# A change to a kernel

A Trainium2 kernel in Tile. Each change is traced through the code before it is run; then its result is given, and at the end why.

## The inputs

From the reference program:

~~~python
D_MODEL = 1024
BATCH = 1
SEQ = 1024
DEPTH = 2
GRID_W = 64
CTX_LEN = 256
HEAD_DIM = 64
ROPE_THETA = 10000.0
NORM_EPS = 1e-6
Q_BLOCK = 128
D_FF = 4 * D_MODEL
N_MOD = 6
MIX_HALF = D_MODEL // 2
GLA_HEADS = 4
GLA_DV = MIX_HALF // GLA_HEADS
GLA_DK = GLA_DV // 2
GLA_RANK = 16
GLA_NORMALIZER = 16.0
GLA_CHUNK = 64
GLA_QK = GLA_HEADS * GLA_DK
GLA_V = GLA_HEADS * GLA_DV
GQA_HEADS = MIX_HALF // HEAD_DIM
GQA_KV_HEADS = 2
HY_CH = MIX_HALF
HY_ORDER = 2
HY_SHORT = 3
HY_BANDS = 16
HY_EMB = 2 * HY_BANDS + 1
HY_FFN = 64
HY_TARGET = 1e-2
HY_FAST_PCT = 0.3
HY_SLOW_PCT = 1.5
HY_COLS = (HY_ORDER + 1) * HY_CH
DIFF_HEADS = MIX_HALF // (2 * HEAD_DIM)
DIFF_QK = DIFF_HEADS * 2 * HEAD_DIM
DIFF_V = DIFF_HEADS * 2 * HEAD_DIM
EVEN_COLS = 2 * GLA_QK + 2 * GLA_V + 2 * GLA_RANK + (GQA_HEADS + 2 * GQA_KV_HEADS) * HEAD_DIM
EVEN_MIX = GLA_V + GQA_HEADS * HEAD_DIM
ODD_COLS = HY_COLS + 2 * DIFF_QK + DIFF_V
ODD_MIX = HY_CH + DIFF_V
~~~

The reference program's inputs, by name, type and shape:

~~~text
x: float32 [1, 1024, 1024]
c: float32 [1, 1024]
ctx: float32 [1, 256, 1024]
c_ctx: float32 [1024]
w_ada: float32 [2, 1024, 6144]
b_ada: float32 [2, 6144]
norm_g: float32 [2, 4, 1024]
w_mlp_in: float32 [2, 1024, 4096]
w_mlp_out: float32 [2, 4096, 1024]
ev_w_in: float32 [1, 1024, 2336]
ev_w_lr: float32 [1, 2, 16, 256]
ev_b_lr: float32 [1, 2, 256]
ev_gla_g: float32 [1, 128]
ev_qk_g: float32 [1, 2, 64]
ev_w_out: float32 [1, 1024, 1024]
od_w_in: float32 [1, 1024, 3072]
od_conv_w: float32 [1, 3, 1536]
od_conv_b: float32 [1, 1536]
od_f_w1: float32 [1, 33, 64]
od_f_b1: float32 [1, 64]
od_f_w2: float32 [1, 64, 64]
od_f_b2: float32 [1, 64]
od_f_w3: float32 [1, 64, 2048]
od_hy_bias: float32 [1, 2, 512]
od_lam: float32 [1, 4, 64]
od_diff_g: float32 [1, 128]
od_w_out: float32 [1, 1024, 1024]
~~~

## The kernel

This version passes the check below. Parts that the changes do not touch are left out, as marked.

~~~python
from contextlib import ExitStack
import math
import concourse.bass as bass
import concourse.tile as tile
from concourse import mybir
from concourse._compat import with_exitstack
F32 = mybir.dt.float32
FR = mybir.dt.float32r
U32 = mybir.dt.uint32
ACTF = mybir.ActivationFunctionType
ALU = mybir.AluOpType
AX = mybir.AxisListType
PSUM = bass.MemoryType.PSUM
DRAM = bass.MemoryType.DRAM
D = 1024
# ... lines 16 to 18 left out
NC_T = 2
NX_T = 8
NT = NC_T + NX_T
# ... lines 22 to 26 left out
def f(ap):
    return ap.bitcast(F32)
def setup(g, stack, tc, ins):
# ... lines 30 to 34 left out
    g.small = stack.enter_context(tc.tile_pool(name="small", bufs=4))
    g.dram = stack.enter_context(tc.tile_pool(name="dscr", bufs=1, space=DRAM))
# ... lines 37 to 53 left out
    nc.scalar.activation(e, cc, ACTF.Exp, scale=-1.0)
    nc.vector.tensor_scalar(e, e, 1.0, None, op0=ALU.add)
    nc.vector.reciprocal(e, e)
    nc.vector.tensor_tensor(g.sc, cc.rearrange("p s k -> p k s"), e.rearrange("p s k -> p k s"), op=ALU.mult)
def banks(g, st, name, **bufs):
    g.ps = st.enter_context(g.tc.tile_pool(name=name, bufs=1, space=PSUM, reuse_waits="tile"))
    g.ps_bufs = bufs
def psa(g, shape, dt=F32, name="pa", tag="tr"):
    return g.ps.tile(shape, dt, name=name, tag=tag, bufs=g.ps_bufs[tag])
def psb(g, name="pb"):
    return psa(g, [128, 1024], name=name, tag="pb")
def split(g, hi, lo, src):
    g.nc.scalar.activation(hi, src, ACTF.Copy)
    g.nc.vector.tensor_tensor(lo, src, f(hi), op=ALU.subtract)
def mm3(g, out, terms):
    nc = g.nc
    n = len(terms)
    for i, (ah, al, bh, bl) in enumerate(terms):
# ... lines 72 to 74 left out
def rstd(g, ss, n, dim):
    nc = g.nc
    t = g.small.tile([128, 4, n], F32, name="rs_t", tag=f"rs{n}")
    v, y, a, r = t[:, 0, :], t[:, 1, :], t[:, 2, :], t[:, 3, :]
    nc.vector.tensor_scalar(v, ss, 1.0 / dim, EPS, op0=ALU.mult, op1=ALU.add)
    nc.scalar.activation(y, v, ACTF.Ln)
    nc.scalar.activation(y, y, ACTF.Exp, scale=-0.5)
    nc.vector.scalar_tensor_tensor(a, v, -0.5, y, op0=ALU.mult, op1=ALU.mult)
    nc.vector.tensor_tensor(a, a, y, op=ALU.mult)
    nc.vector.scalar_tensor_tensor(r, a, 1.5, y, op0=ALU.add, op1=ALU.mult)
    return r
MODS = {2: ("G", 1), 3: ("B", None), 4: ("A", 2), 5: ("G", 3), 0: ("B", None), 1: ("A", 0)}
def pipelined(items):
    live = []
    items = iter(items)
    while True:
        item = next(items, None)
        if item is not None:
            live.append([list(item), ()])
        if not live:
            return
        for it in reversed(live):
            it[1] = it[0].pop(0)(*it[1])
        live = [it for it in live if it[0]]
        yield
def mod_rows(g, pool, layer, j, ps, n, tag="ada_row"):
    nc = g.nc
    kind, grow = MODS[j]
    b = pool.tile([2, D], F32, name="ada_b", tag=tag, bufs=3)
    nc.sync.dma_start(out=b[0:n], in_=g.i["b_ada"][layer:layer + 1, j * D:(j + 1) * D].partition_broadcast(n))
    r = pool.tile([2, D], F32, name="ada_r", tag=tag, bufs=3)
    nc.vector.tensor_tensor(r[0:n], ps[0:n], b[0:n], op=ALU.add)
    if grow is not None:
        gr = pool.tile([2, D], F32, name="ada_g", tag=tag, bufs=3)
        nc.sync.dma_start(out=gr[0:n], in_=g.i["norm_g"][layer, grow:grow + 1, :].partition_broadcast(n))
        if kind == "A":
            nc.vector.scalar_tensor_tensor(r[0:n], r[0:n], 1.0, gr[0:n], op0=ALU.add, op1=ALU.mult)
        else:
            nc.vector.tensor_tensor(r[0:n], r[0:n], gr[0:n], op=ALU.mult)
    if kind == "G":
        m = g.dram.tile([n, D], F32, name=f"mods{layer}{j}")
        nc.sync.dma_start(out=m, in_=r[0:n])
        g.mods[layer, j] = m
        return
    ps = psa(g, [128, KT, 2], name="ada_t", tag="pb")
    for k in range(KT):
        nc.tensor.transpose(ps[:, k, 0:n], r[0:n, k * 128:(k + 1) * 128], g.ident[0:n, 0:n])
    c = g.const.tile([128, KT, 2], F32, name=f"cols{layer}{j}")
    nc.scalar.copy(c[:, :, 0:n], ps[:, :, 0:n])
    g.cols_of[layer, j] = c
def w_ada(g, layer, j, kt):
    return g.i["w_ada"][layer, kt * 128:(kt + 1) * 128, j * D:(j + 1) * D]
def ada_first(g, pool):
    nc = g.nc
    for j in (1, 0):
        ps = psb(g, "ada_ps")
        for kt in range(KT):
            w = g.wt.tile([128, D], F32, name="w_ada", tag=("whi", "wlo")[kt % 2])
# ... lines 133 to 136 left out
        mod_rows(g, pool, 0, j, ps, 2, "tmp")
def ada_rest(g, pool, chunks, bufs=3):
    nc = g.nc
    for layer, j in chunks:
        n = 2 if layer == 0 or j < 2 else 1
        acc = [pool.tile([128, D], F32, name="ada_acc", tag="ada_acc", bufs=2) for _ in range(n)]
        for kt in range(KT):
            w = pool.tile([128, D], F32, name="w_ada", tag="w_ada", bufs=bufs)
            nc.sync.dma_start(out=w, in_=w_ada(g, layer, j, kt))
            for s in range(n):
                if kt == 0:
                    nc.vector.tensor_scalar(acc[s], w, g.sc[:, 0, s:s + 1], None, op0=ALU.mult)
                else:
                    nc.vector.scalar_tensor_tensor(acc[s], w, g.sc[:, kt, s:s + 1], acc[s], op0=ALU.mult, op1=ALU.add)
            yield
        ps = psb(g, "ada_ps")
        for s in range(n):
            hi = pool.tile([128, D], FR, name="ada_hi", tag="ada_hi")
            lo = pool.tile([128, D], FR, name="ada_lo", tag="ada_lo")
            nc.scalar.activation(hi, acc[s], ACTF.Copy)
            nc.gpsimd.tensor_tensor(lo, acc[s], f(hi), op=ALU.subtract)
            for h in range(2):
                sl = slice(h * 512, h * 512 + 512)
                for w, x in enumerate((hi, lo)):
                    nc.tensor.matmul(ps[0:n, sl], g.cols[:, s, 0:n], x[:, sl],
                                     start=(s == 0 and w == 0), stop=(s == n - 1 and w == 1))
        mod_rows(g, pool, layer, j, ps, n)
        yield
def mod(g, pool, layer, j, streams, name="mod", **kw):
    out = []
    for s in streams:
        o = pool.tile([128, D], F32, name=name, **kw)
        g.nc.sync.dma_start(out=o, in_=g.mods[layer, j][s:s + 1, :].partition_broadcast(128))
        out.append(o)
    return out
def weave(main, *others):
    due = [0.0] * len(others)
    for _ in main:
        for i, (gen, rate) in enumerate(others):
            due[i] += rate
            while due[i] >= 1.0:
                due[i] -= 1.0
                next(gen, None)
# ... lines 180 to 190 stand in the diff
        self.x = []
        for i in range(2):
            hi = pool.tile([128, KT, 512], FR, name="ftx_hi", tag="ftx_hi", bufs=2)
            lo = pool.tile([128, KT, 512], FR, name="ftx_lo", tag="ftx_lo", bufs=2)
            self.x.append((hi, lo))
    def dst(self, t, k0, nk):
        if t < NC_T:
            sl = slice(t * 128, t * 128 + 128)
            return self.c[:, k0:k0 + nk, 0, sl], self.c[:, k0:k0 + nk, 1, sl]
        hi, lo = self.x[(t - NC_T) // 4]
        sl = slice((t - NC_T) % 4 * 128, (t - NC_T) % 4 * 128 + 128)
        return hi[:, k0:k0 + nk, sl], lo[:, k0:k0 + nk, sl]
    def lhs(self, t, kt):
        if t < NC_T:
            sl = slice(t * 128, t * 128 + 128)
            return self.c[:, kt, 0, sl], self.c[:, kt, 1, sl]
        hi, lo = self.x[(t - NC_T) // 4]
        sl = slice((t - NC_T) % 4 * 128, (t - NC_T) % 4 * 128 + 128)
        return hi[:, kt, sl], lo[:, kt, sl]
def to_feat(g, ft, t, src, k0=0, nk=KT):
    nc = g.nc
    for q in range(0, nk, 4):
        ps = psa(g, [128, 4, 128], name="tr_ps")
        for k in range(4):
            nc.tensor.transpose(ps[:, k, :], src[:, (q + k) * 128:(q + k + 1) * 128], g.ident)
        hi, lo = ft.dst(t, k0 + q, 4)
        split(g, hi, lo, ps)
def to_feat_mod(g, pool, ft, t, h, layer, j, bufs=2):
    nc = g.nc
    s = 1 if t < NC_T else 0
    a, b = g.cols_of[layer, j + 1], g.cols_of[layer, j]
    for q in range(0, KT, 4):
        ps = psa(g, [128, 4, 128], name="tr_ps")
        for k in range(4):
            nc.tensor.transpose(ps[:, k, :], h[:, (q + k) * 128:(q + k + 1) * 128], g.ident)
        hi, lo = ft.dst(t, q, 4)
        m = pool.tile([128, 4, 128], F32, name="tfm", tag="tfm", bufs=bufs)
        for k in range(4):
            ak, bk = a[:, q + k, s:s + 1], b[:, q + k, s:s + 1]
            if k % 2:
                nc.scalar.activation(m[:, k, :], ps[:, k, :], ACTF.Identity, bias=bk, scale=ak)
            else:
                nc.vector.tensor_scalar(m[:, k, :], ps[:, k, :], ak, bk, op0=ALU.mult, op1=ALU.add)
        split(g, hi, lo, m)
def w_tiles(g, w, pieces, n):
    nc = g.nc
    out = []
    for k2 in range(KT // 2):
# ... lines 239 to 245 left out
        hi = g.wt.tile([128, 2, n], FR, name="w_hi", tag="whi")
        lo = g.wt.tile([128, 2, n], FR, name="w_lo", tag="wlo")
        split(g, hi, lo, raw)
        for k in range(2):
            out.append((hi[:, k, :], lo[:, k, :]))
    return out
def start(t, stages):
    return (lambda: stages[0](t),) + stages[1:]
def proj(g, ft, w, blocks):
    wts = {}
    lag = max(len(b[2]) for b in blocks)
    def product(i, n, t):
        if i not in wts:
            wts[i] = w_tiles(g, w, blocks[i][0], n)
        ps = psa(g, [128, 512], name="pj_ps", tag="ac")
        mm3(g, ps[:, 0:n], [ft.lhs(t, kt) + wts[i][kt] for kt in range(KT)])
        return t, ps[:, 0:n]
    for i, (pieces, tiles, before, after) in enumerate(blocks):
        n = sum(p[1] for p in pieces)
        for t in tiles:
            first = before or (lambda t: (t,),) * lag
            mm = (lambda t, i=i, n=n: product(i, n, t),)
            yield start(t, first + mm + after)
def x_rows(ap, t):
# ... lines 270 to 272 left out
    if t < NC_T:
        return c[t * 128:(t + 1) * 128, :]
    return x[(t - NC_T) * 128:(t - NC_T + 1) * 128, :]
# ... lines 276 to 280 left out
def in_proj0(g, ftp):
    nc = g.nc
    src = (g.i["ctx"][0], g.i["x"][0])
    g.p0 = [g.dram.tile([128, GQA_Q], F32, name=f"p0_{t}") for t in range(NT)]
    g.gq = [g.dram.tile([128, 8, 128], F32, name=f"gq_{t}") for t in range(NT)]
    g.gk = g.dram.tile([128, 4, NT * 128], F32, name="gk")
    g.gv = g.dram.tile([128, NT, 256], F32, name="gv")
    w = g.i["ev_w_in"][0]
    ft = FeatT(g, ftp, True)
    with ExitStack() as st:
        stg = st.enter_context(g.tc.tile_pool(name="ip_stg", bufs=3, reuse_waits="tile"))
        pr = st.enter_context(g.tc.tile_pool(name="ip_pr", bufs=1, reuse_waits="tile"))
        gq = pr.tile([128, 64], F32, name="gq_gq")
        gk = pr.tile([128, 64], F32, name="gq_gk")
        nc.sync.dma_start(out=gq, in_=g.i["ev_qk_g"][0, 0:1, :].partition_broadcast(128))
        nc.sync.dma_start(out=gk, in_=g.i["ev_qk_g"][0, 1:2, :].partition_broadcast(128))
        tabs = rope_tables(g, pr, "tq")
        def head_prep(src, nh, t, gain):
            r = head_rstd(g, pr, src, nh, 64)
            nc.vector.tensor_tensor(src, src, r.unsqueeze(2).to_broadcast([128, nh, 64]), op=ALU.mult)
            nc.gpsimd.tensor_tensor(src, src, gain.unsqueeze(1).to_broadcast([128, nh, 64]), op=ALU.mult)
            if t < NC_T:
                return src
            return rope(g, pr, src, nh, tabs[0][:, t - NC_T, :], tabs[1][:, t - NC_T, :])
        def keep(c0):
            def go(t, ps):
                st = stg.tile([128, 512], F32, name="stg", tag="stg")
                nc.scalar.copy(st, ps)
                nc.scalar.dma_start(out=g.p0[t][:, c0:c0 + 512], in_=st)
            return go,
        def prep_kv(t, ps):
# ... lines 312 to 314 left out
            vs = pr.tile([128, 2, 2, 64], FR, name="v_st", tag="v_st")
            split(g, vs[:, :, 0, :], vs[:, :, 1, :], st[:, 160:288].rearrange("p (h d) -> p h d", d=64))
            nc.sync.dma_start(out=g.gv[:, t, :], in_=f(vs).rearrange("p h w d -> p (h w d)"))
            o = head_prep(st[:, 32:160].rearrange("p (h d) -> p h d", d=64), 2, t, gk)
            ks = pr.tile([128, 2, 2, 2, 64], FR, name="k_st", tag="x_st", bufs=2)
            for h in range(2):
                split(g, ks[:, h, 0], ks[:, h, 1], o[:, h:h + 1, :].to_broadcast([128, 2, 64]))
            return t, ks
        def turn_kv(t, ks):
            ps = psa(g, [128, 4, 128], FR, name="kt_ps")
            to_heads(g, ps, lambda i: ks[:, i // 2, i % 2].rearrange("p a d -> p (a d)"), 4)
            kT = pr.tile([128, 4, 128], FR, name="kT", tag="x_T")
            nc.scalar.copy(kT, ps)
            nc.scalar.dma_start(out=g.gk[:, :, t * 128:(t + 1) * 128], in_=f(kT))
        def prep_q(t, ps):
# ... lines 330 to 332 left out
            qs = pr.tile([128, 8, 2, 64], FR, name="q_st", tag="x_st", bufs=2)
            split(g, qs[:, :, 0, :], qs[:, :, 1, :], o)
# ... lines 335 to 343 left out
        with g.tc.tile_pool(name="ip0", bufs=1, reuse_waits="tile") as p0:
            ada_first(g, p0)
            def norm(t):
                x_t = p0.tile([128, D], F32, name="x_in", tag="x_in", bufs=3)
# ... lines 348 to 351 left out
            def turn(t, h):
                to_feat_mod(g, pr, ft, t, h, 0, 0)
                return t,
# ... lines 355 to 359 left out
        bg = st.enter_context(g.tc.tile_pool(name="ip_bg", bufs=1, reuse_waits="tile"))
        weave(pipelined(items), (ada_rest(g, bg, [(0, j) for j in (2, 3, 4, 5)] + [(1, 1), (1, 0)]), 1.35))
# ... lines 362 to 381 left out
def head_rstd(g, pool, src, nh, dim):
# ... lines 383 to 385 left out
    ss = g.small.tile([128, nh], F32, name="hr_ss", tag=f"hr_ss{nh}")
    nc.vector.tensor_reduce(ss, sq, axis=AX.X, op=ALU.add)
# ... lines 388 to 411 left out
def gqa(g, y_put):
    nc = g.nc
    with ExitStack() as st:
# ... lines 415 to 417 left out
        pr = st.enter_context(g.tc.tile_pool(name="gq_pr", bufs=2))
# ... lines 419 to 502 left out
def gla(g, st, y_put):
    nc = g.nc
    cs = st.enter_context(g.tc.tile_pool(name="gl_c", bufs=1, reuse_waits="tile"))
    wk = st.enter_context(g.tc.tile_pool(name="gl_w", bufs=2, reuse_waits="tile"))
# ... lines 507 to 522 left out
    for i in range(2):
        lrT.append(cs.tile([33, 128], F32, name=f"lrT{i}"))
        nc.vector.memset(lrT[i][32:33, :], 1.0)
        qblk.append(cs.tile([128, 4, 2, 128], F32, name=f"qblk{i}"))
        vblk.append(cs.tile([128, 4, 2, 128], F32, name=f"vblk{i}"))
        ab.append(cs.tile([128, 4, 2, 128], F32, name=f"ab{i}"))
# ... lines 529 to 533 left out
    def gate(src):
# ... lines 535 to 543 left out
    def decay(t, b, p, lr):
# ... lines 545 to 550 left out
        nc.scalar.activation(la, gk, ACTF.Abs)
        nc.scalar.activation(la, la, ACTF.Exp, scale=-1.0)
        nc.scalar.activation(la, la, ACTF.Ln, bias=1.0)
        nc.vector.scalar_tensor_tensor(la, gk, 0.0, la, op0=ALU.min, op1=ALU.subtract)
        return t, b, p, la
    def weights(t, b, p, la):
        la4 = gate(la)
        bps = psa(g, [128, 512], name="b_ps", tag="ac")
        eps = psa(g, [128, 512], name="e_ps", tag="ac")
        for z in range(2):
            nc.tensor.matmul(gate(bps)[:, :, z, :], tri[:, z, :], la4[:, :, z, :], start=True, stop=True)
            nc.tensor.matmul(gate(eps)[:, :, z, :], tri[:, 2 + z, :], la4[:, :, z, :], start=True, stop=True)
# ... lines 563 to 565 left out
        nc.scalar.activation(eb, bps, ACTF.Exp)
        nc.scalar.activation(ei, bps, ACTF.Exp, scale=-1.0)
        nc.scalar.activation(ee, eps, ACTF.Exp)
# ... lines 569 to 571 left out
        nc.vector.tensor_tensor(gate(qi), gate(eb), q4.unsqueeze(2).to_broadcast([128, 4, 2, 64]), op=ALU.mult)
        kb = k4.unsqueeze(2).to_broadcast([128, 4, 2, 64])
        nc.vector.tensor_tensor(gate(ei), gate(ei), kb, op=ALU.mult)
        nc.gpsimd.tensor_tensor(gate(ee), gate(ee), kb, op=ALU.mult)
        return t, b, eb, ei, ee, qi
    def turn(t, b, eb, ei, ee, qi):
        v = wk.tile([128, 4, 128], F32, name="gl_v", tag="gl_v", bufs=3)
        nc.sync.dma_start(out=v, in_=vcols(t))
        qps = psa(g, [128, 4, 128], name="qT_ps")
        for h in range(4):
            nc.tensor.transpose(qps[:, h, :], qi[:, h * 128:(h + 1) * 128], g.ident)
        qinT[t] = cs.tile([128, 4, 128], F32, name=f"qinT{t}")
        nc.scalar.copy(qinT[t], qps)
        nc.scalar.copy(qblk[b][0:64, :, 0, :], qps[0:64])
        nc.vector.tensor_copy(qblk[b][64:128, :, 1, :], qps[64:128])
        kps = psa(g, [128, 4, 128], name="kT_ps")
        for h in range(4):
            nc.tensor.transpose(kps[:, h, :], ei[:, h * 128:(h + 1) * 128], g.ident)
        kinT = wk.tile([128, 4, 128], F32, name="gl_kinT", tag="gl_kinT")
        nc.scalar.copy(kinT, kps)
        tps = psa(g, [128, 4, 128], name="eT_ps")
        for h in range(4):
            nc.tensor.transpose(tps[:, h, :], eb[:, h * 128:(h + 1) * 128], g.ident)
        nc.vector.tensor_copy(dec[0:64, t], tps[0:64, :, 63:128:64])
        nc.vector.tensor_copy(dec[64:128, t], tps[64:128, :, 0:128:64])
        return t, b, ee, kinT, v
    def inner(t, b, ee, kinT, v):
# ... lines 599 to 606 left out
        nc.gpsimd.tensor_tensor(aT, ab[b][:, :, 0, :], ab[b][:, :, 1, :], op=ALU.add)
        return t, b, ee, v, aT
    def fwd_next(t, c):
        if c == 0:
            return slot[t], 1
        return (slot[t + 1], 0) if t + 1 < NT else None
    def bwd_next(t, c):
        if c == 1:
            return slot[t], 0
        if t == 0:
            return slot[NT - 1], 1
        return None if t == NC_T else (slot[t - 1], 1)
    def states(t, b, ee, v, aT):
# ... lines 620 to 626 left out
        nc.scalar.activation(o_in[t], ops, ACTF.Copy, scale=0.125)
        for c in (1, 0):
# ... lines 629 to 632 left out
            if nx:
                for h in range(4):
                    nc.vector.scalar_tensor_tensor(
                        nx[0][64:128, nx[1], h, :], slot[t][64:128, c, h, :], dec[64:128, t, h, c:c + 1],
                        kv[64:128, h, c, :], op0=ALU.mult, op1=ALU.add)
    def forward(t):
        for c in range(2):
            nx = fwd_next(t, c)
            if nx:
                for h in range(4):
                    d = nx[0][0:64, nx[1], h, :]
                    nc.vector.scalar_tensor_tensor(
                        d, slot[t][0:64, c, h, :], dec[0:64, t, h, c:c + 1], d, op0=ALU.mult, op1=ALU.add)
# ... lines 646 to 650 left out
        nc.scalar.activation(sgf, sgf, ACTF.Exp, scale=-1.0)
        nc.scalar.activation(sgf, sgf, ACTF.Ln, bias=1.0)
        nc.scalar.activation(sgf, sgf, ACTF.Exp, scale=-1.0)
# ... lines 654 to 656 left out
    def outer(t, sg):
# ... lines 658 to 661 left out
        for c in range(2):
            rows = slice(c * 64, c * 64 + 64)
            nc.vector.scalar_tensor_tensor(o[rows], ops[rows, :, c, :], 0.125, o_in[t][rows], op0=ALU.mult, op1=ALU.add)
        return t, sg, o
    def norm(t, sg, o):
        r = head_rstd(g, wk, o, 4, 128)
        for h in range(4):
            nc.vector.scalar_tensor_tensor(sg[:, h, :], o[:, h, :], r[:, h:h + 1], sg[:, h, :],
                                           op0=ALU.mult, op1=ALU.mult)
        y_put(t, 0, sg.rearrange("p h e -> p (h e)"))
    nc.vector.memset(slot[0][0:64, 0], 0.0)
    nc.vector.memset(slot[NC_T - 1][64:128, 1], 0.0)
    yield
    order = list(reversed(range(NC_T))) + list(reversed(range(NC_T, NT)))
# ... lines 676 to 688 stand in the diff
def y_stages(g, pool, ft, y_of):
    def load(t):
        y = pool.tile([128, D], F32, name="y_in", tag="tmp", bufs=4)
        y_of(t, y)
        return t, y
    def turn(t, y):
        to_feat(g, ft, t, y)
        return t,
    return load, turn
def out_proj(g, w, ft, tiles, pool, load, x_src, gates, after):
    nc = g.nc
    wts = []
    def product(t):
        if not wts:
            for kt in range(KT):
                raw = g.raw.tile([128, D], F32, name="wo_raw", tag="raw")
                nc.sync.dma_start(out=raw, in_=w[kt * 128:(kt + 1) * 128, :])
                hi = pool.tile([128, D], FR, name=f"wo_hi{kt}")
                lo = pool.tile([128, D], FR, name=f"wo_lo{kt}")
                split(g, hi, lo, raw)
                wts.append((hi, lo))
        ps = psb(g, "op_ps")
        for c in range(2):
            cs = slice(c * 512, c * 512 + 512)
            mm3(g, ps[:, cs], [ft.lhs(t, kt) + tuple(x[:, cs] for x in wts[kt]) for kt in range(KT)])
        return t, ps
    def residual(t, ps):
# ... lines 716 to 725 stand in the diff
    NB = DFF // 256
    acc = {t: pool.tile([128, D], F32, name=f"acc{t}") for t in range(NC_T, NT)}
    cacc = [psb(g, "cacc") for _ in range(NC_T)] if has_ctx else None
# ... lines 729 to 735 stand in the diff
            fi = 2 * b + i
            for dst in (up, dn):
                raw = g.raw.tile([128, KT, 128], F32, name="w_raw", tag="raw")
                if dst is up:
                    src = w1[:, fi * 128:(fi + 1) * 128].rearrange("(k p) c -> p k c", p=128)
                else:
                    src = w2[fi * 128:(fi + 1) * 128, :].rearrange("p (k c) -> p k c", c=128)
                nc.sync.dma_start(out=raw, in_=src)
                hi = g.wt.tile([128, KT, 128], FR, name="w_hi", tag="whi")
                lo = g.wt.tile([128, KT, 128], FR, name="w_lo", tag="wlo")
                split(g, hi, lo, raw)
                dst.append((hi, lo))
        wts[b] = up, [tuple(x.rearrange("p k c -> p (k c)") for x in d) for d in dn]
    def up(b, gr, i):
        h1, l1 = wts[b][0][i]
        ps = psa(g, [128, 512], name="up_ps", tag="ac")
        r = pool.tile([128, 512], F32, name="up_r", tag="up_r", bufs=2)
        hi = pool.tile([128, 512], FR, name="hid_hi", tag="hid_hi", bufs=4)
        lo = pool.tile([128, 512], FR, name="hid_lo", tag="hid_lo", bufs=4)
        if gr == "c":
            n = 256
            for kt in range(KT):
                nc.tensor.matmul(ps, h1[:, kt, :], ft.c[:, kt].rearrange("p a t -> p (a t)"),
                                 start=(kt == 0), stop=False)
                nc.tensor.matmul(ps[:, 0:256], l1[:, kt, :], ft.c[:, kt, 0, :], start=False, stop=(kt == KT - 1))
            nc.scalar.copy(r[:, 0:n], ps[:, 256:512])
            nc.vector.tensor_tensor(r[:, 0:n], ps[:, 0:256], r[:, 0:n], op=ALU.add)
            nc.vector.tensor_scalar(r[:, 0:n], r[:, 0:n], 0.0, None, op0=ALU.max)
        else:
            n = 512
            xh, xl = ft.x[gr]
            mm3(g, ps, [(h1[:, kt, :], l1[:, kt, :], xh[:, kt, :], xl[:, kt, :]) for kt in range(KT)])
            nc.scalar.activation(r, ps, ACTF.Relu)
        nc.scalar.activation(hi[:, 0:n], r[:, 0:n], ACTF.Square)
# ... lines 770 to 772 left out
    def down(b, gr, hid):
        last = b == NB - 1
        for i in range(NC_T if gr == "c" else 4):
            sl = slice(i * 128, i * 128 + 128)
            t = i if gr == "c" else NC_T + gr * 4 + i
            wide = cacc[i] if gr == "c" else None if has_ctx else psb(g, "dn_ps")
            for c in range(2):
                cs = slice(c * 512, c * 512 + 512)
                ps = psa(g, [128, 512], name="dn_ps") if wide is None else wide[:, cs]
                for k, ((hi, lo), (h2, l2)) in enumerate(zip(hid, wts[b][1])):
                    first = k == 0 and (gr != "c" or b == 0)
                    end = k == 1 and (gr != "c" or last)
# ... lines 785 to 787 left out
                if wide is None:
                    a = acc[t][:, cs]
                    if b == 0:
                        nc.scalar.copy(a, ps)
                    else:
                        nc.vector.tensor_tensor(a, ps, a, op=ALU.add)
            if wide is not None and gr != "c":
                if b == 0:
# ... lines 796 to 818 stand in the diff
    for b, gr in steps:
        if gr == groups[-1] and b + 1 < NB:
            weights(b + 1)
        hid = [up(b, gr, i) for i in range(2)]
        if prev:
# ... lines 824 to 835 stand in the diff
    with g.tc.tile_pool(name="op", bufs=1, reuse_waits="tile") as pool:
        gates = mod(g, pool, 0, 2, (0, 1), "gate", tag="gate", bufs=2)
        def norm(t, x_t, tmp):
            nc.sync.dma_start(out=x1.t[t], in_=x_t)
            pre_norm(g, x_t, tmp)
            return t, tmp
# ... lines 842 to 857 stand in the diff
        with g.tc.tile_pool(name="ip_pr1", bufs=1, reuse_waits="tile") as pr:
            tabs = rope_tables(g, pr, "tx")
            def roped(t, ps):
                s = stg.tile([128, 8, 64], F32, name="stg", tag="stg")
                nc.scalar.copy(s.rearrange("p h d -> p (h d)"), ps)
                if t < NC_T:
                    return s
                return rope(g, pr, s, 8, tabs[0][:, t - NC_T, :], tabs[1][:, t - NC_T, :])
            def prep_q(t, ps):
                o = roped(t, ps)
                qs = pr.tile([128, 2, 8, 64], FR, name="dq_s", tag="x_st", bufs=2)
                split(g, qs[:, 0], qs[:, 1], o)
                return t, qs
            def turn_q(t, qs):
                qT = pr.tile([128, 4, 2, 128], FR, name="dq_T", tag="dq_T")
# ... lines 873 to 876 left out
                qg, t0 = (t - NC_T) // 4, (t - NC_T) % 4 * 128
                nc.scalar.dma_start(out=g.dq[:, qg, :, :, t0:t0 + 128].rearrange("p h w t -> p (h w) t"),
                                    in_=f(qT).rearrange("p h w t -> p (h w) t"))
            def prep_k(t, ps):
                o = roped(t, ps)
                ks = pr.tile([128, 8, 2, 64], FR, name="dk_s", tag="x_st", bufs=2)
                split(g, ks[:, :, 0, :], ks[:, :, 1, :], o)
                return t, ks
            def turn_k(t, ks):
                kT = pr.tile([128, 8, 128], FR, name="dk_T", tag="dq_T")
                for q in range(2):
                    ps = psa(g, [128, 4, 128], FR, name="dk_ps")
# ... lines 889 to 900 stand in the diff
        for j in range(3):
            nc.sync.dma_start(out=cw[:, :, j], in_=g.i["od_conv_w"][0, j].rearrange("(k p) -> p k", p=128))
        nc.sync.dma_start(out=cw[:, :, 3], in_=g.i["od_conv_b"][0].rearrange("(k p) -> p k", p=128))
        bg = ada_rest(g, st.enter_context(g.tc.tile_pool(name="ip_bg1", bufs=1, reuse_waits="tile")),
                      [(1, j) for j in (2, 3, 4, 5)], 2)
        for j in range(3):
            wt = w_tiles(g, w, [(j * 512, 512)], 512)
            cvs = []
            for i in range(4):
# ... lines 910 to 912 left out
                for gr in range(2):
                    ps = psa(g, [128, 512], name="hy_ps", tag="ac")
                    xh, xl = ft.x[gr]
                    mm3(g, ps, [(wt[kt][0][:, i * 128:(i + 1) * 128], wt[kt][1][:, i * 128:(i + 1) * 128],
                                 xh[:, kt, :], xl[:, kt, :]) for kt in range(KT)])
                    nc.scalar.copy(u[:, 1 + gr * 512:513 + gr * 512], ps)
                cv = cvp.tile([128, 1024], F32, name="hy_cv", tag="hy_cv", bufs=5)
                c = j * 4 + i
                nc.scalar.activation(cv, u[:, 1:1025], ACTF.Identity, bias=cw[:, c, 3:4], scale=cw[:, c, 1:2])
                nc.vector.scalar_tensor_tensor(cv, u[:, 0:1024], cw[:, c, 0:1], cv, op0=ALU.mult, op1=ALU.add)
                nc.vector.scalar_tensor_tensor(cv, u[:, 2:1026], cw[:, c, 2:3], cv, op0=ALU.mult, op1=ALU.add)
                cvs.append(cv)
# ... lines 925 to 933 left out
def hy_hidden(g):
    nc = g.nc
    g.hid_d = g.dram.tile([128, 1024], F32, name="hid_d")
# ... lines 937 to 939 left out
    with g.tc.tile_pool(name="hyh", bufs=1, reuse_waits="tile") as p:
# ... lines 941 to 951 left out
        def sine(dst, ps, b, n):
# ... lines 953 to 956 left out
            nc.vector.tensor_scalar(a, ps, b, None, op0=ALU.add)
            nc.vector.tensor_scalar(k, a, 1.0 / two_pi, 12582912.0, op0=ALU.mult, op1=ALU.add)
            nc.vector.tensor_scalar(k, k, 12582912.0, None, op0=ALU.subtract)
            nc.vector.scalar_tensor_tensor(a, k, -c1, a, op0=ALU.mult, op1=ALU.add)
            nc.vector.scalar_tensor_tensor(a, k, -c2, a, op0=ALU.mult, op1=ALU.add)
            nc.vector.tensor_scalar(a, a, 3.1415925, -3.1415925, op0=ALU.min, op1=ALU.max)
            g.last_sin = nc.scalar.activation(dst, a, ACTF.Sin)
# ... lines 964 to 976 left out
        g.tc.add_manual_dep(pre.ins if hasattr(pre, "ins") else pre, getattr(g.last_sin, "ins", g.last_sin).name,
                            mybir.DependencyInfo(mybir.DependencyClass.NoSync, mybir.DependencyReason.DATA),
                            reason="the table set stays loaded after the last sine")
        nc.sync.dma_start(out=g.hid_d, in_=h2)
def split_dram(g, pool, src, n, name):
    d = g.dram.tile([128, n, 2, 128], F32, name=name)
    for b in range(0, n, 4):
# ... lines 984 to 986 left out
        split(g, hl[:, :, 0, :], hl[:, :, 1, :], raw)
        g.nc.sync.dma_start(out=d[:, b:b + 4], in_=f(hl))
    return d
def const_split(g, pool, src, shape, name):
    raw = pool.tile(shape, F32, name=f"{name}_raw", tag="cs_raw")
    g.nc.sync.dma_start(out=raw, in_=src)
    hi = pool.tile(shape, FR, name=f"{name}_hi")
    lo = pool.tile(shape, FR, name=f"{name}_lo")
    split(g, hi, lo, raw)
    return hi, lo
class Spectra:
# ... lines 998 to 1017 left out
    def tile(self, name, dt=F32, bufs=2):
        return self.pool.tile([128, HY], dt, name=name, tag=name, bufs=bufs)
    def load(self, gi):
# ... lines 1021 to 1023 left out
        hi, lo = self.tile("hy_bh", FR), self.tile("hy_bl", FR)
        split(g, hi, lo, bt)
        return hi, lo
    def group(self, mat, hl):
        ps = psa(self.g, [128, HY], name="sp_ps", tag="hy")
# ... lines 1029 to 1034 left out
def hy_filters(g, pool):
    nc = g.nc
    g.hk = [g.dram.tile([GB, 128, HY], F32, name=f"hk{o}") for o in range(2)]
# ... lines 1038 to 1046 left out
    nc.scalar.activation(hlo, h2, ACTF.Copy)
    nc.scalar.activation(hid[0:64], h2[0:64], ACTF.Copy)
# ... lines 1049 to 1051 left out
    def taps_first(o):
# ... lines 1053 to 1058 left out
        split(g, w3a, w3b, raw)
        bias = pool.tile([1, HY], F32, name="hy_bias", tag="hy_bias")
        nc.sync.dma_start(out=bias, in_=g.i["od_hy_bias"][0, o:o + 1, :])
        def taps(t2, d):
# ... lines 1063 to 1069 left out
            if t2 == 0 and d == 0:
                nc.vector.tensor_tensor(h[0:1, :], h[0:1, :], bias, op=ALU.add)
            hi, lo = sp.tile(f"hy_hh{d}", FR), sp.tile(f"hy_hl{d}", FR)
            split(g, hi, lo, h)
# ... lines 1074 to 1082 left out
        return pipelined((lambda t2=t2: taps2(t2), first) for t2 in (0, 4, 1, 7, 2, 6, 3, 5))
    def second(o):
# ... lines 1085 to 1087 left out
        def keep(gi, mat, hl):
            k = sp.tile("hy_k")
            nc.scalar.copy(k, sp.group(mat, hl))
            nc.scalar.dma_start(out=g.hk[o][gi], in_=k)
        return pipelined((lambda gi=gi: load(gi), keep) for gi in range(GB))
    yield from taps_first(0)
    one = taps_first(1)
    for n, _ in enumerate(second(0)):
# ... lines 1096 to 1100 left out
def hy_conv(g, pool):
    nc = g.nc
    g.hy = g.dram.tile([1024, HY], F32, name="hy")
# ... lines 1104 to 1118 left out
    def product(gi, ka, kb, m, mi, hl):
        ps = sp.group(m, hl)
        xs = sp.tile("hy_xs", bufs=1)
        nc.scalar.activation(xs[0:64], ps[64:128], ACTF.Copy, scale=-1.0)
        nc.scalar.activation(xs[64:128], ps[0:64], ACTF.Copy)
        nc.vector.tensor_tensor(ka, ps, ka, op=ALU.mult)
        nc.gpsimd.tensor_tensor(xs, xs, kb, op=ALU.mult)
        nc.gpsimd.tensor_tensor(ka, ka, xs, op=ALU.add)
        yh, yl = sp.tile("hy_yh", FR), sp.tile("hy_yl", FR)
        split(g, yh, yl, ka)
# ... lines 1129 to 1133 left out
    def split_z(t2, z):
        zh, zl = sp.tile("hy_yh", FR), sp.tile("hy_yl", FR)
        split(g, zh, zl, z)
# ... lines 1137 to 1143 left out
    def split_e(t2, z):
        es = []
        for c in range(2):
            eh, el = sp.tile("hy_bh", FR), sp.tile("hy_bl", FR)
            split(g, eh, el, sp.a[:, c, t2, :])
            cs = slice(c * 128, c * 128 + 128)
            es.append((g1[0][:, cs], g1[1][:, cs], eh, el))
        return t2, z, es
    def inverse(t2, z, es):
        ps = psa(g, [128, HY], name="y_ps", tag="hy")
        mm3(g, ps, es)
        nc.vector.tensor_tensor(z, ps, z, op=ALU.mult)
        return t2, z
    def keep(t2, z):
        nc.sync.dma_start(out=rows(g.hy, t2), in_=z)
    yield from pipelined((lambda t2=t2: load_z(0, t2), split_z, first) for t2 in range(8))
    for o in range(2):
        yield from pipelined((lambda gi=gi, o=o: load(o, gi), product, back) for gi in range(GB))
        end = (split_z, first) if o == 0 else (keep,)
        yield from pipelined((lambda t2=t2, o=o: load_z(1 + o, t2), split_e, inverse) + end for t2 in range(8))
LAM_INIT = 0.8 - 0.6 * math.exp(-0.3 * 1)
def diff_attn(g, st, y_put):
    nc = g.nc
    tb = st.enter_context(g.tc.tile_pool(name="df_tb", bufs=1, reuse_waits="tile"))
    kv = st.enter_context(g.tc.tile_pool(name="df_kv", bufs=2, reuse_waits="tile"))
    pr = st.enter_context(g.tc.tile_pool(name="df_pr", bufs=1, reuse_waits="tile"))
# ... lines 1170 to 1178 left out
    for i in range(2):
        nc.vector.tensor_tensor(lp[:, 2 * i], lp[:, 2 * i], lp[:, 2 * i + 1], op=ALU.mult)
        nc.vector.tensor_reduce(lm[:, i:i + 1], lp[:, 2 * i], axis=AX.X, op=ALU.add)
    nc.scalar.activation(lm[:, 0:2], lm[:, 0:2], ACTF.Exp)
    nc.vector.tensor_tensor(lm[:, 2:3], lm[:, 1:2], lm[:, 0:1], op=ALU.subtract)
    nc.vector.tensor_scalar(lm[:, 2:3], lm[:, 2:3], -LAM_INIT, None, op0=ALU.add)
    nlam = lm[:, 2:3]
    heads, qTs, state = {}, {}, {}
    def load(h):
# ... lines 1188 to 1194 stand in the diff
        q = kv.tile([128, 2, 2, 512], FR, name="dqT", tag="dqT")
        for c in range(2):
            src = g.dq[c * 64:c * 64 + 64, qg, h].rearrange("d w t -> d (w t)")
            nc.sync.dma_start(out=f(q[:, c]).rearrange("p w t -> p (w t)"),
                              in_=src.unsqueeze(0).to_broadcast([2, 64, 1024]))
        qTs[u] = q
    def score(u, i):
        h, qg = u
        if i == 0:
            state[u] = (g.small.tile([128, 4, 2, 2], F32, name="df_l", tag="df_l"), [],
                        g.small.tile([128, 4, 4], F32, name="df_r", tag="df_r"))
        l, ps, r = state[u]
        p = []
        for c in range(2):
            qs = [qTs[u][:, c, w, i * 128:(i + 1) * 128] for w in range(2)]
            sc, sx = scores(g, qs, (heads[h][0][:, c, :],) * 2, True)
            a = pr.tile([128, NT * 128], F32, name="df_pp", tag="df_pp", bufs=8) if c == 0 else \
                pr.tile([128, NT * 128], F32, name="df_p1", tag="df_p1", bufs=1)
            softmax_parts(g, a, l[:, i, c, :], sc, sx, neg)
            p.append(a)
        nc.vector.tensor_tensor(r[:, i, 0:2], l[:, i, :, 0], l[:, i, :, 1], op=ALU.add)
        nc.vector.reciprocal(r[:, i, 2:4], r[:, i, 0:2])
        nc.vector.scalar_tensor_tensor(r[:, i, 3:4], r[:, i, 3:4], nlam, r[:, i, 0:1], op0=ALU.mult, op1=ALU.mult)
        nc.vector.scalar_tensor_tensor(p[0], p[1], r[:, i, 3:4], p[0], op0=ALU.mult, op1=ALU.add)
        ps.append(p[0])
    outs = {}
    def front(u, kt):
        a = state[u][1]
        ps = psa(g, [128, 4, 128], name="pt_ps")
        for i in range(4):
            nc.tensor.transpose(ps[:, i, :], a[i][:, kt * 128:(kt + 1) * 128], g.ident)
        hi = pr.tile([128, 512], FR, name="pt_hi", tag="pt_hi", bufs=2)
        lo = pr.tile([128, 512], FR, name="pt_lo", tag="pt_lo", bufs=2)
        split(g, hi, lo, ps.rearrange("p a b -> p (a b)"))
        return u, kt, hi, lo
    def back(u, kt, hi, lo):
# ... lines 1231 to 1236 left out
        nc.tensor.matmul(o_ps, v[:, kt, 0, :], lo, start=False, stop=(kt == NT - 1))
        return u,
    def out(u):
        o_sb = pr.tile([128, 512], F32, name="o_sb", tag="o_sb")
        nc.scalar.copy(o_sb, outs.pop(u))
        return u, o_sb
    def finish(u, o_sb):
        h, qg = u
        r = state.pop(u)[2]
        ps = psa(g, [128, 4, 128], name="ot_ps")
        for i in range(4):
            nc.tensor.transpose(ps[:, i, :], o_sb[:, i * 128:(i + 1) * 128], g.ident)
        o = pr.tile([128, 4, 128], F32, name="df_o", tag="df_o")
        for i in range(4):
            nc.scalar.activation(o[:, i, :], ps[:, i, :], ACTF.Copy, scale=r[:, i, 2:3])
        rr = head_rstd(g, pr, o, 4, 128)
        for i in range(4):
            nc.vector.scalar_tensor_tensor(o[:, i, :], o[:, i, :], rr[:, i:i + 1], gain, op0=ALU.mult, op1=ALU.mult)
            y_put(NC_T + qg * 4 + i, h * 128, o[:, i, :])
# ... lines 1256 to 1262 left out
    def ksteps():
        for n, u in enumerate(units):
# ... lines 1265 to 1270 left out
            for kt in range(NT):
                if nxt and kt % 2 == 0 and kt < 8:
                    score(nxt, kt // 2)
                yield (lambda u=u, kt=kt: front(u, kt), back) + ((out, finish) if kt == NT - 1 else ())
    yield from pipelined(ksteps())
def layer1_tail(g, y_of, ft, wt, x2, sink):
    nc = g.nc
    x3 = Scratch(g, "x3")
    tiles = range(NC_T, NT)
    with g.tc.tile_pool(name="op1", bufs=1, reuse_waits="tile") as pool:
        gates = mod(g, pool, 1, 2, (0,), "gate")
        def norm(t, x_t, tmp):
            nc.sync.dma_start(out=x3.t[t], in_=x_t)
            pre_norm(g, x_t, tmp)
            return t, tmp
        out_proj(g, g.i["od_w_out"][0], ft, tiles, pool, y_stages(g, pool, ft, y_of), x2, gates,
# ... lines 1287 to 1293 stand in the diff
    setup(g, ctx, tc, ins)
    def dense(n):
        st = ExitStack()
        banks(g, st, f"ps_d{n}", tr=2, ac=2, pb=2)
        g.raw = st.enter_context(tc.tile_pool(name=f"raw{n}", bufs=2 if n == 0 else 3, reuse_waits="tile"))
        ftp = st.enter_context(tc.tile_pool(name=f"ft{n}", bufs=1, reuse_waits="tile"))
        def wt():
            return st.enter_context(tc.tile_pool(name=f"wt{n}", bufs=5, reuse_waits="tile"))
        return st, ftp, wt
    st, ftp, wt = dense(0)
    with st:
        g.wt = wt()
        hy_hidden(g)
        in_proj0(g, ftp)
    yd = [g.dram.tile([128, D], F32, name=f"yd_{t}") for t in range(NT)]
    def put(dst, off):
        def go(t, c0, cols):
            tc.nc.sync.dma_start(out=dst[t][:, off + c0:off + c0 + cols.shape[-1]], in_=cols)
        return go
    gqa(g, put(yd, 512))
    with ExitStack() as st:
        banks(g, st, "ps_gl", tr=2, ac=2, pb=2)
        run(gla(g, st, put(yd, 0)))
    with ExitStack() as st:
        banks(g, st, "ps_hf", tp=2, hy=4, pb=1)
        run(hy_filters(g, st.enter_context(tc.tile_pool(name="hf", bufs=1, reuse_waits="tile"))))
    x2 = Scratch(g, "x2")
# ... lines 1321 to 1333 stand in the diff
        banks(g, st, "ps_d", tr=2, o=1, sc=1, pb=1, hy=2)
        conv = hy_conv(g, st.enter_context(tc.tile_pool(name="hcv", bufs=1, reuse_waits="tile")))
        weave(diff_attn(g, st, put(y1d, 0)), (conv, 0.85))
    st, ftp, wt = dense(2)
    def y1_load(t, d):
# ... lines 1339 to 1346 stand in the diff
def _consts():
    import numpy as np
    f4 = np.float32
    c = {"k_ident": np.eye(128, dtype=f4)}
    t = np.arange(1024)
    inv = (f4(10000.0) ** (-np.arange(16, dtype=f4) / f4(16))).astype(f4)
    ang = np.concatenate([(t // 64).astype(f4)[:, None] * inv, (t % 64).astype(f4)[:, None] * inv], -1)
    c["k_cos"] = np.repeat(np.cos(ang).astype(f4), 2, axis=1)
# ... lines 1355 to 1405 left out
def kernel(**inputs):
# ... lines 1407 to 1413 left out
    for n, a in vals.items():
        arrays[f"in_{n}"] = a
        aps[n] = nc.dram_tensor(f"in_{n}", a.shape, mybir.dt.from_np(a.dtype), kind="ExternalInput").ap()
    out = nc.dram_tensor("out_x", (1, 1024, D), F32, kind="ExternalOutput").ap()
# ... lines 1418 to 1421 left out
~~~

## The check

Each version is built for the chip and then run in the instruction-level simulator with its race detector on. The run must end, and the outputs must be finite and agree with the reference within bounds. A version can fail by a data race, a semaphore race, a deadlock, NaN or inf, wrong values, a read of memory that it has not written, or a refusal by the build. The simulator fills memory that was never written with NaN and refuses most reads of bytes that still belong to an earlier tile. Tile gives a tile its slot at its first write; tiles of one tag take their slots in the order in which the code first writes them, while other ready work may be reordered; a deadlock over slots is found when the kernel is built.

## Change 1, to the kernel above

~~~diff
--- before.py
+++ after.py
@@ -180,11 +180,15 @@
     for gen, _ in others:
         for _ in gen:
             pass
-def pre_norm(g, x_t, h):
+def pre_norm(g, x_t, h, act=False):
     nc = g.nc
     ss = g.small.tile([128, 1], F32, name="pn_ss", tag="pn_ss")
     nc.scalar.activation(h, x_t, ACTF.Square, accum_out=ss)
-    nc.vector.tensor_scalar(h, x_t, rstd(g, ss, 1, D), None, op0=ALU.mult)
+    r = rstd(g, ss, 1, D)
+    if act:
+        nc.scalar.activation(h, x_t, ACTF.Copy, scale=r)
+    else:
+        nc.vector.tensor_scalar(h, x_t, r, None, op0=ALU.mult)
 class FeatT:
     def __init__(self, g, pool, ctx_on):
         self.c = pool.tile([128, KT, 2, 256], FR, name="ftc", tag="ftc") if ctx_on else None
@@ -676,13 +680,17 @@
     yield from pipelined((lambda t=t, n=n: load(t, n % 2), decay, weights, turn, inner, states)
                          for n, t in enumerate(order))
     yield from pipelined((lambda t=t: forward(t), outer, norm) for t in range(NT))
-def post_norm(g, y, x_t, gate, tmp, junk, n):
-    nc = g.nc
-    ss = g.small.tile([128, 1], F32, name="po_ss", tag="po_ss")
-    nc.scalar.activation(junk, y, ACTF.Square, accum_out=ss)
-    r = rstd(g, ss, 1, D)
+def post_norm(g, y, x_t, gate, tmp, junk, pool=True):
+    nc = g.nc
+    ss = g.small.tile([128, 3], F32, name="po_ss", tag="po_ss")
+    w = junk.shape[-1]
+    for i in range(D // w):
+        nc.scalar.activation(junk, y[:, i * w:(i + 1) * w], ACTF.Square, accum_out=ss[:, i:i + 1])
+    if w < D:
+        nc.vector.tensor_tensor(ss[:, 2:3], ss[:, 0:1], ss[:, 1:2], op=ALU.add)
+    r = rstd(g, ss[:, 2:3] if w < D else ss[:, 0:1], 1, D)
     nc.vector.scalar_tensor_tensor(tmp, y, r, gate, op0=ALU.mult, op1=ALU.mult)
-    (nc.vector if n % 2 else nc.gpsimd).tensor_tensor(x_t, x_t, tmp, op=ALU.add)
+    (nc.gpsimd if pool else nc.vector).tensor_tensor(x_t, x_t, tmp, op=ALU.add)
 def run(gen):
     for _ in gen:
         pass
@@ -716,10 +724,10 @@
         x_t = pool.tile([128, D], F32, name="x_in", tag="x_in", bufs=3)
         nc.sync.dma_start(out=x_t, in_=x_rows(x_src, t))
         tmp = pool.tile([128, D], F32, name="po_t", tag="tmp", bufs=4)
-        post_norm(g, ps, x_t, gates[1 if t < NC_T else 0], tmp, tmp, t)
+        post_norm(g, ps, x_t, gates[1 if t < NC_T else 0], tmp, tmp, t % 2 == 0)
         return t, x_t, tmp
     run(pipelined(start(t, load + (product, residual) + after) for t in tiles))
-def mlp(g, layer, ft, has_ctx, pool, x_src, after):
+def mlp(g, layer, ft, has_ctx, pool, x_src):
     nc = g.nc
     w1 = g.i["w_mlp_in"][layer]
     w2 = g.i["w_mlp_out"][layer]
@@ -729,7 +737,6 @@
     groups = (["c"] if has_ctx else []) + [0, 1]
     wts = {}
     gates = []
-    tail = []
     def weights(b):
         up, dn = [], []
         for i in range(2):
@@ -796,23 +803,19 @@
                     nc.scalar.copy(acc[t], wide)
                 else:
                     nc.vector.tensor_tensor(acc[t], wide, acc[t], op=ALU.add)
-            if last:
-                stages = (lambda t, y=cacc[i] if gr == "c" else acc[t]: residual(t, y),) + after(pool)
-                tail.append([list(start(t, stages)), ()])
-                advance()
-    def residual(t, y):
+    def residual(t):
         if not gates:
             gates.extend(mod(g, pool, layer, 5, range(1 + has_ctx), name="gate", tag="gate", bufs=2))
         x_t = g.raw.tile([128, D], F32, name="x_in", tag="raw")
         nc.sync.dma_start(out=x_t, in_=x_rows(x_src, t))
-        tmp = pool.tile([128, D], F32, name="po_t", tag="ctmp", bufs=2)
-        free = tmp if t < NC_T else y
-        post_norm(g, y, x_t, gates[1 if t < NC_T else 0], free, tmp, t)
+        if t < NC_T:
+            y = cacc[t]
+            free = junk = pool.tile([128, D], F32, name="po_t", tag="ctmp", bufs=2)
+        else:
+            y = free = acc[t]
+            junk = pool.tile([128, 512], F32, name="po_j", tag="up_r", bufs=2)
+        post_norm(g, y, x_t, gates[1 if t < NC_T else 0], free, junk)
         return t, x_t, free
-    def advance():
-        for it in tail:
-            it[1] = it[0].pop(0)(*it[1])
-        tail[:] = [it for it in tail if it[0]]
     steps = [(b, gr) for b in range(NB) for gr in groups]
     weights(0)
     prev = None
@@ -824,12 +827,11 @@
             down(*prev)
         prev = (b, gr, hid)
     down(*prev)
-    while tail:
-        advance()
+    return residual
 class Scratch:
     def __init__(self, g, name):
         self.t = [g.dram.tile([128, D], F32, name=f"{name}_{t}") for t in range(NT)]
-def layer0_tail(g, y_of, ft, wt, sink):
+def layer0_tail(g, y_of, ft, wt, st):
     nc = g.nc
     x1 = Scratch(g, "x1")
     src = (g.i["ctx"][0], g.i["x"][0])
@@ -842,16 +844,25 @@
         out_proj(g, g.i["ev_w_out"][0], ft, range(NT), pool, y_stages(g, pool, ft, y_of), src, gates,
                  (norm, lambda t, h: to_feat_mod(g, pool, ft, t, h, 0, 3)))
     g.wt = wt()
-    with g.tc.tile_pool(name="mlp", bufs=1, reuse_waits="tile") as pool:
-        mlp(g, 0, ft, True, pool, x1, sink)
+    pool = st.enter_context(g.tc.tile_pool(name="mlp", bufs=1, reuse_waits="tile"))
+    return pool, mlp(g, 0, ft, True, pool, x1)
 HY = 512
 GB = 16
+def in_proj1_v(g, ft, pool, before):
+    nc = g.nc
+    g.dv = g.dram.tile([128, 4, NT, 2, 128], F32, name="dv")
+    def keep(t, ps):
+        hi = pool.tile([128, 512], FR, name="dv_hi", tag="hid_hi", bufs=4)
+        lo = pool.tile([128, 512], FR, name="dv_lo", tag="hid_lo", bufs=4)
+        split(g, hi, lo, ps)
+        for w, x in enumerate((hi, lo)):
+            nc.sync.dma_start(out=g.dv[:, :, t, w, :], in_=f(x).rearrange("p (h e) -> p h e", h=4))
+    run(pipelined(proj(g, ft, g.i["od_w_in"][0], [([(2560, 512)], range(NT), before, (keep,))])))
 def in_proj1(g, ft):
     nc = g.nc
     w = g.i["od_w_in"][0]
     g.dq = g.dram.tile([128, 2, 4, 2, 512], F32, name="dq")
     g.dk = g.dram.tile([128, 8, NT * 128], F32, name="dk")
-    g.dv = g.dram.tile([128, 4, NT, 256], F32, name="dv")
     g.hv = [g.dram.tile([1024, HY], F32, name=f"hv{j}") for j in range(3)]
     with ExitStack() as st:
         stg = st.enter_context(g.tc.tile_pool(name="ip_stg", bufs=3, reuse_waits="tile"))
@@ -889,12 +900,7 @@
                     to_heads(g, ps, lambda i: ks[:, q * 4 + i].rearrange("p a d -> p (a d)"), 4)
                     nc.scalar.copy(kT[:, q * 4:q * 4 + 4, :], ps)
                 nc.scalar.dma_start(out=g.dk[:, :, t * 128:(t + 1) * 128], in_=f(kT))
-            def keep_v(t, ps):
-                vs = pr.tile([128, 4, 2, 128], FR, name="dv_s", tag="dv_s")
-                split(g, vs[:, :, 0, :], vs[:, :, 1, :], ps.rearrange("p (h e) -> p h e", h=4))
-                nc.sync.dma_start(out=g.dv[:, :, t, :], in_=f(vs).rearrange("p h w e -> p h (w e)"))
-            run(pipelined(proj(g, ft, w, [([(2048, 512)], range(NT), (), (prep_k, turn_k)),
-                                          ([(2560, 512)], range(NT), (), (keep_v,)),
+                run(pipelined(proj(g, ft, w, [([(2048, 512)], range(NT), (), (prep_k, turn_k)),
                                           ([(1536, 512)], range(NC_T, NT), (), (prep_q, turn_q))])))
         cvp = st.enter_context(g.tc.tile_pool(name="ip_cv", bufs=1, reuse_waits="tile"))
         cw = cvp.tile([128, 12, 4], F32, name="cw")
@@ -1188,7 +1194,7 @@
         k = kv.tile([128, 2, NT * 128], FR, name="dkT", tag="dkT")
         nc.sync.dma_start(out=f(k), in_=g.dk[:, 2 * h:2 * h + 2, :])
         v = kv.tile([128, NT, 2, 128], FR, name="dvT", tag="dvT")
-        nc.sync.dma_start(out=f(v).rearrange("p t w e -> p t (w e)"), in_=g.dv[:, h])
+        nc.sync.dma_start(out=f(v).rearrange("p t w e -> p t (w e)"), in_=g.dv[:, h].rearrange("p t w e -> p t (w e)"))
         heads[h] = k, v
     def load_q(u):
         h, qg = u
@@ -1287,7 +1293,8 @@
                  (norm, lambda t, h: to_feat_mod(g, pool, ft, t, h, 1, 3)))
     g.wt = wt()
     with g.tc.tile_pool(name="mlp1", bufs=1, reuse_waits="tile") as pool:
-        mlp(g, 1, ft, False, pool, x3, sink)
+        residual = mlp(g, 1, ft, False, pool, x3)
+        run(pipelined(start(t, (residual, sink)) for t in tiles))
 @with_exitstack
 def tile_kernel(ctx, tc, ins, out):
     g = Ctx()
@@ -1321,13 +1328,16 @@
     st, ftp, wt = dense(1)
     with st:
         ft = FeatT(g, ftp, True)
-        def next_layer(pool):
+        with ExitStack() as s2:
+            pool, residual = layer0_tail(g, lambda t, d: tc.nc.sync.dma_start(out=d, in_=yd[t]), ft, wt, s2)
             def norm(t, x_t, free):
                 tc.nc.sync.dma_start(out=x2.t[t], in_=x_t)
-                pre_norm(g, x_t, free)
+                pre_norm(g, x_t, free, True)
                 return t, free
-            return norm, lambda t, h: to_feat_mod(g, pool, ft, t, h, 1, 0, 1)
-        layer0_tail(g, lambda t, d: tc.nc.sync.dma_start(out=d, in_=yd[t]), ft, wt, next_layer)
+            def turn(t, h):
+                to_feat_mod(g, pool, ft, t, h, 1, 0, 1)
+                return t,
+            in_proj1_v(g, ft, pool, (residual, norm, turn))
         in_proj1(g, ft)
     y1d = [g.dram.tile([128, HY], F32, name=f"y1d_{t}") for t in range(NT)]
     with ExitStack() as st:
@@ -1339,8 +1349,8 @@
         tc.nc.sync.dma_start(out=d[:, 0:512], in_=g.hy[(t - NC_T) * 128:(t - NC_T + 1) * 128, :])
         tc.nc.sync.dma_start(out=d[:, 512:1024], in_=y1d[t])
     with st:
-        layer1_tail(g, y1_load, FeatT(g, ftp, False), wt, x2, lambda pool: (
-            lambda t, x_t, free: tc.nc.sync.dma_start(out=out[0, (t - NC_T) * 128:(t - NC_T + 1) * 128, :], in_=x_t),))
+        layer1_tail(g, y1_load, FeatT(g, ftp, False), wt, x2, lambda t, x_t, free:
+                    tc.nc.sync.dma_start(out=out[0, (t - NC_T) * 128:(t - NC_T + 1) * 128, :], in_=x_t))
 _INS = ["x", "c", "ctx", "c_ctx", "w_ada", "b_ada", "norm_g", "w_mlp_in", "w_mlp_out", "ev_w_in", "ev_w_lr", "ev_b_lr",
         "ev_gla_g", "ev_qk_g", "ev_w_out", "od_w_in", "od_conv_w", "od_conv_b", "od_f_w1", "od_f_b1", "od_f_w2",
         "od_f_b2", "od_f_w3", "od_hy_bias", "od_lam", "od_diff_g", "od_w_out"]
~~~

### Trace

1. The hunks in order.
 - `pre_norm`: new `act` flag; the scaling moves to ScalarE when it is true.
 - `post_norm`: `n` becomes `pool`; `po_ss` grows to [128, 3]; the squares are summed in pieces of `junk` width.
 - `out_proj`: passes `t % 2 == 0`.
 - `mlp`: `after`, `tail` and `advance` go; `residual(t)` is returned; `junk` takes tag `up_r` for x tiles.
 - `layer0_tail`: the pool enters the caller's stack; it returns `pool, residual`.
 - `in_proj1_v`: new; creates `g.dv` as [128, 4, NT, 2, 128], stages in tags `hid_hi`/`hid_lo`.
 - `in_proj1`: `g.dv` and `keep_v` go; the `run(...)` line is rewritten with another indentation.
 - `diff_attn.load`: the `g.dv` read gains a rearrange.
 - `layer1_tail`, `tile_kernel`: callers adapted.

2. `pre_norm`. `nc.scalar.activation(h, x_t, ACTF.Copy, scale=r)` takes r as a [128, 1] column of the `rs1` tile. The Trainium skill's ScalarE page gives scale as an immediate or a [128,1] pointer operand. h held the squares as junk and is overwritten whole, after the sum has gone into `ss`. The operands are legal and the value is x·r, as before.

3. `post_norm` with 512-wide junk. w = 512, D // w = 2: i = 0 writes `ss[:, 0:1]` from y[:, 0:512], i = 1 writes `ss[:, 1:2]` from y[:, 512:1024]. Column 2 gets the sum and `rstd` reads column 2. With w = 1024 only column 0 is written and only column 0 is read. Does an unwritten column get read? No: `ss[:, 2:3] if w < D else ss[:, 0:1]` picks a written one each time.

4. In-place use for x tiles: `y = free = acc[t]`. Both squares read y before `scalar_tensor_tensor(tmp, y, r, gate)` overwrites y, because r depends on them. The output equals the input element for element, a full overlap with no shift. For t < 2, y is `cacc[t]` in PSUM and is read by ScalarE and VectorE; the product goes to the SBUF tile `ctmp`. The GpSimd add takes x_t and free, both SBUF. GpSimd never touches PSUM, so that access is legal. `out_proj` gives `pool` true for even t, matching the old `n % 2` choice.

5. Pipeline of `in_proj1_v`. Stages are residual, norm, turn, product, keep. `before` has three entries, so `first = before`. Trip 0: residual(0). Trip 1: residual(1), norm(0). Trip 2: residual(2), norm(1), turn(0). Trip 3: residual(3), norm(2), turn(1), product(0). Product(0) calls `w_tiles`, four `raw` tiles, while x_t(3) holds one of the three `raw` slots until norm(3) in trip 4. Do the weights starve? The other two slots are freed by each split, and norm(3) waits on nothing the weights produce; other ready work may be issued ahead of a waiting write. The four hi/lo pairs fit in the 5 slots of `whi` and `wlo`, at 4096 bytes each, as the MLP's [128, 8, 128] tiles are. No cycle appears. The middle trip t = 5 is the same with weights resident; the last, t = 9, drains with keep(9).

6. Features. `turn(t)` writes the slices of `ft` for t and returns `t,`. `product` then reads `ft.lhs(t, kt)` for the same t. The last MLP matmuls read `ft` earlier in code order, so Tile orders the overwrite after them. PSUM: `cacc` holds both `pb` banks' tiles, and the new stages use only `tr` and `ac`. Each tile is closed by its own stage.

7. `g.dv`. Write: `g.dv[:, :, t, w, :]` is [128, 4, 128], and `f(x).rearrange("p (h e) -> p h e", h=4)` is [128, 4, 128]. Tags `hid_hi`/`hid_lo` keep [128, 512] with bufs 4. Read: `g.dv[:, h]` is [128, 10, 2, 128], rearranged to [128, 10, 256], which matches v. t runs 0 to 9, w runs 0 and 1, and all h are covered. The values are written under this name before the read. The pool is still open, since `in_proj1_v` stands inside `with ExitStack() as s2`.

8. `in_proj1`: who now runs the K and Q projections? In the old text `run(pipelined(proj(g, ft, w, [([(2048, 512)]...` stood at 12 spaces, the level of `def turn_k`. The new line is
 `+                run(pipelined(proj(g, ft, w, [([(2048, 512)], range(NT), (), (prep_k, turn_k)),`
 at 16 spaces. The preceding statement in `turn_k` is `nc.scalar.dma_start(out=g.dk[:, :, t * 128:(t + 1) * 128], in_=f(kT))`, also at 16, and `keep_v`, which used to separate them, is gone. Is the 16 perhaps the level of some enclosing block? The body level of the `with ... as pr` block is 12 spaces: `tabs = rope_tables(...)`, `def roped`, `def prep_q`, `def turn_k` all stand there. So the line parses, with no syntax fault, as the last statement of `turn_k`.

9. Following that. `turn_k` is only named inside the tuple `(prep_k, turn_k)` of this very `run` call, which sits in its own body. Nothing at 12 spaces calls it: the next printed line is `cvp = st.enter_context(...)` at 8 spaces. So in `in_proj1` the `pr` block builds the rope tables, defines functions, and leaves. `prep_k`, `turn_k`, `prep_q` and `turn_q` are never executed. The recursion never starts, so there is no endless loop at trace time.

10. Consequences. `g.dk` is written only by `turn_k` and `g.dq` only by `turn_q`, among the printed lines. Both are DRAM tiles created at the top of `in_proj1`. Does the new `in_proj1_v` write them? It writes only `g.dv`. In `diff_attn`, `load(h)` issues `nc.sync.dma_start(out=f(k), in_=g.dk[:, 2 * h:2 * h + 2, :])`, and the q load takes `src = g.dq[c * 64:c * 64 + 64, qg, h]`. For h = 0 the first reads 2 × 1280 floats in each of 128 rows, all never written. This holds on every schedule.

11. The rest. The convolution loop follows at its own level and uses `ft.x` and `w_tiles` as before. `layer1_tail` runs `start(t, (residual, sink))`; residual returns `t, x_t, free`, matching the sink's three arguments, and all of t = 2..9 are stored to `out`. The lambda no longer takes a pool, and the caller passes it directly. Both close.

12. Weighing. The only fault found is the indentation that swallows the K and Q projections. It shows first when `diff_attn` loads `g.dk` and `g.dq`: tiles with no writer. The forecast is a read of never-written memory. If such a DMA were let through, the NaN fill would carry into the scores, so NaN is the second candidate; finite wrong values are not expected.

Verdict before the run: it reads memory that it has not written, or goes out of bounds (chance of passing: 2 in 100).

### Result

The version produced NaN or inf.

~~~text
NonfiniteError: dk_16871 has 327680 nan elements, 100%
~~~

## Trying a fix

Steps 8 to 10 found this fault: `run(...)` swallowed by `turn_k`. The message's dk_16871 is likely `g.dk`; 327680 is 128 × 2 × 1280, the slice one `load(h)` takes, all NaN. The repair must return the call to the `with` body, where it executes once.

~~~diff
--- before.py
+++ after.py
@@ -901,5 +901,5 @@
                     nc.scalar.copy(kT[:, q * 4:q * 4 + 4, :], ps)
                 nc.scalar.dma_start(out=g.dk[:, :, t * 128:(t + 1) * 128], in_=f(kT))
-                run(pipelined(proj(g, ft, w, [([(2048, 512)], range(NT), (), (prep_k, turn_k)),
+            run(pipelined(proj(g, ft, w, [([(2048, 512)], range(NT), (), (prep_k, turn_k)),
                                           ([(1536, 512)], range(NC_T, NT), (), (prep_q, turn_q))])))
         cvp = st.enter_context(g.tc.tile_pool(name="ip_cv", bufs=1, reuse_waits="tile"))
~~~

At 12 spaces the call runs inside the open `ip_pr1` pool, so `turn_k` fills `g.dk` for all ten tiles and `turn_q` fills `g.dq` for the eight x tiles. These projections ran before the change, and without tag `dv_s` the pool is smaller. What remains is a second fault hidden behind the NaN: the new `g.dv` layout or the shared MLP pool. The shapes agree and the build already accepted that part, so a pass is likely. Chance of passing: 90 in 100.

The patched version passed the check.

The run confirms that the patched version passes; it was not run on a chip. It does not test apart the `g.dv` layout or the shared MLP pool. The patch cures the fault: the call runs once again in the `with` body, and `g.dk` and `g.dq` get their writers. It adds no order and gives up no part of the change. Naming `g.dk` as the tile in the message rested on the name `dk`, which `in_proj1` gives to that tile, and on the count; the pass agrees with it.

## Why change 1 failed

Python's indentation decides the case: a statement that continues a nested function's body at its level runs only when that function is called. Before the change, `run(` stood at the level of the `def` lines, after `keep_v`, so the `with` body itself executed it, and the DMAs in `turn_k` and `turn_q` filled both DRAM tiles before `diff_attn` loaded them.

A chip would be harmed too (not run): by the code, K and Q are never computed there, so attention would use whatever those DRAM bytes held.

The trace in hindsight. The cause was right, but the kind of failure was ranked one place off. Steps 8 and 9 decided it. Step 12 was wrong to put NaN second, as "the second candidate": the result is reported as NaN, found in `dk` itself, not in the scores. The check's text says that unwritten memory is filled with NaN, which fits that report. Step 10 rested on "among the printed lines"; the 100% NaN count settles that no left-out line wrote the slice reported. The failing version got past the build, where a deadlock over slots is found, so the slot question of step 5 was already settled. The ordering in step 6 is borne out by the pass of the patched version, which has the same lines there, and for the simulator only.

To carry over. When a change rewrites or moves a call that follows a nested function, or deletes what stood between them, compare the call's indentation with the enclosing block and confirm that something still executes the writers of each DRAM tile read later.
